# A change to a kernel

A Trainium2 kernel in Tile for eight cores. Each change is traced through the code before it is run; then its result is given, and at the end why.

## The inputs

From the reference program:

~~~python
D_MODEL = 1024
BATCH = 1
SEQ = 1024
DEPTH = 1
CTX_LEN = 256
GRID_W = 64
D_MIX = 1024
HEAD_DIM = 64
N_Q_HEADS = 8
N_KV_HEADS = 2
Q_PER_KV = N_Q_HEADS // N_KV_HEADS
D_ATTN = N_Q_HEADS * HEAD_DIM
D_KV = N_KV_HEADS * HEAD_DIM
N_GM_GROUPS = 8
GM_GROUP_DIM = 64
D_GM = N_GM_GROUPS * GM_GROUP_DIM
CHUNK = 128
Q_BLOCK = 128
D_IN = D_ATTN + 2 * D_KV + 2 * D_GM
ROPE_THETA = 10000.0
N_EXPERTS = 16
CAPACITY_FACTOR = 2
EXPERT_FF = 2048
EPS = 1e-6
kernel_name = "hybrid_gqa_gmlp_ecmoe_dit_layer"
_drawn_inputs = setup_float32
def setup_float32(seed: int = 0) -> dict:
    key = jax.random.key(0)
    ks = jax.random.split(key, 21)
    f32 = jnp.float32
    L = DEPTH
    def nrm(k, shape, s):
        return jax.random.normal(k, shape, f32) * s
    return {
        "x": nrm(ks[0], (BATCH, SEQ, D_MODEL), 1.0),
        "c": nrm(ks[1], (BATCH, D_MODEL), 1.0),
        "ctx": nrm(ks[2], (BATCH, CTX_LEN, D_MODEL), 1.0),
        "c_ctx": nrm(ks[3], (D_MODEL,), 1.0),
        "w_mod": nrm(ks[4], (L, D_MODEL, 6 * D_MODEL), D_MODEL ** -0.5),
        "b_mod": nrm(ks[5], (L, 6 * D_MODEL), 0.02),
        "g_mix": 1.0 + nrm(ks[6], (L, D_MODEL), 0.02),
        "g_ffn": 1.0 + nrm(ks[7], (L, D_MODEL), 0.02),
        "w_in": nrm(ks[8], (L, D_MODEL, D_IN), D_MODEL ** -0.5),
        "q_gain": 1.0 + nrm(ks[9], (L, HEAD_DIM), 0.02),
        "k_gain": 1.0 + nrm(ks[10], (L, HEAD_DIM), 0.02),
        "v_gain": 1.0 + nrm(ks[11], (L, D_GM), 0.02),
        "w_s": nrm(ks[12], (L, N_GM_GROUPS, CHUNK, CHUNK), CHUNK ** -0.5),
        "b_s": 1.0 + nrm(ks[13], (L, N_GM_GROUPS, CHUNK), 0.02),
        "w_out": nrm(ks[14], (L, D_MIX, D_MODEL), D_MIX ** -0.5),
        "w_router": nrm(ks[15], (L, D_MODEL, N_EXPERTS), D_MODEL ** -0.5),
        "w1": nrm(ks[16], (L, N_EXPERTS, D_MODEL, EXPERT_FF), D_MODEL ** -0.5),
        "w3": nrm(ks[17], (L, N_EXPERTS, D_MODEL, EXPERT_FF), D_MODEL ** -0.5),
        "w2": nrm(ks[18], (L, N_EXPERTS, EXPERT_FF, D_MODEL), EXPERT_FF ** -0.5),
        "g_final": 1.0 + nrm(ks[19], (D_MODEL,), 0.02),
    }
def setup_float32(seed=0):
    import zlib
    import numpy as np
    out = dict(_drawn_inputs(seed))
    spreads = {}
    factors = {'ctx': 4.481,
     'g_mix': 2.947,
     'g_ffn': 2.778,
     'q_gain': 8.0,
     'k_gain': 8.0,
     'v_gain': 4.111,
     'b_s': 3.405,
     'g_final': 2.832}
    for name, (base, spread) in spreads.items():
        noise = np.random.default_rng([zlib.crc32(name.encode()), seed]).standard_normal(out[name].shape)
        drawn = base * np.exp(spread * noise) if base else spread * noise
        out[name] = __import__('jax').numpy.asarray(drawn.astype(out[name].dtype))
    for name, factor in factors.items():
        out[name] = (out[name] * factor).astype(out[name].dtype)
    return out
def setup_inputs():
    return {k: jnp.asarray(v).astype(jnp.bfloat16) for k, v in setup_float32(0).items()}
~~~

## The kernel

This version passes the check below. Parts that the changes do not touch are left out, as marked.

~~~python
import numpy as np
from concourse import mybir
import concourse.bass as bass
from concourse.libnrt import PhysicalAddress
from concourse.replica_groups import logical_to_physical_core_id
from concourse.kernels.custom_comms.operand import get_peer_info
ALL = ("core_a", "core_b", "hbm")
G = [list(range(8))]
def input_shard_spec():
    return {
        "x": (None, ALL, None),
        "ctx": (None, ALL, None),
        "c": (None, ALL),
        "c_ctx": (ALL,),
        "w_mod": (None, ALL, None),
        "w1": (None, ALL, None, None),
        "w3": (None, ALL, None, None),
        "w2": (None, ALL, None, None),
    }
def _tables():
    p = np.arange(128)
    cf = np.zeros((128, 384), np.float32)
# ... lines 23 to 34 left out
def kernel(tc, ins, outs):
    nc = tc.nc
    bf, f16, f32 = mybir.dt.bfloat16, mybir.dt.float16, mybir.dt.float32
    A, Op = mybir.ActivationFunctionType, mybir.AluOpType
    X = mybir.AxisListType.X
    V, S, P, T, SP = nc.vector, nc.scalar, nc.gpsimd, nc.tensor, nc.sync
    EPS = 1e-6
# ... lines 42 to 47 left out
    sel_d = nc.inline_tensor(sel_np, name="sel_tab")
    def bc(ap, shape):
        return ap.to_broadcast(shape)
    with (
# ... lines 52 to 54 left out
    ):
        SYNC = mybir.DependencyInfo(mybir.DependencyClass.Sync, mybir.DependencyReason.DATA)
        gate = [None]
        def load(out, in_):
            i = SP.dma_start(out=out, in_=in_)
            if gate[0] is not None:
                tc.add_manual_dep(i.ins, gate[0].ins.name, SYNC, reason="pace")
                gate[0] = None
        def view(t, shape, off=0):
            v = t[:, off : off + int(np.prod(shape[1:]))]
            if len(shape) == 3:
                v = v.rearrange("p (a b) -> p a b", a=shape[1])
            return v
        def chunk(src, shape, name):
            v = view(ring.tile([128, 4096], bf, name=name, tag="w"), shape)
            load(v, src)
            return v
        def win(a, b):
            return ins["w_in"][0].rearrange("(t p) n -> p t n", p=128)[:, :, a:b]
        early = tc.sbuf_pool(name="early", bufs=1)
        ep = early.__enter__()
        x = ep.tile([128, 1024], bf, name="x", tag="x")
        cx = ep.tile([32, 1024], bf, name="cx", tag="cx")
        vec = ep.tile([72, 128], bf, name="vec")
        cT = ep.tile([128, 2], bf, name="cT")
        cf = cst.tile([128, 384], f32, name="cf")
# ... lines 81 to 83 left out
        wt0 = ring.tile([128, 4096], bf, name="wt0", tag="w")
# ... lines 85 to 94 left out
        kg = ep.tile([128, 64], bf, name="kg")
        load(kg[:], ins["k_gain"][0].partition_broadcast(128))
        qg = ep.tile([128, 64], bf, name="qg")
        vg = ep.tile([128, 512], bf, name="vg")
        ws = ep.tile([128, 8, 128], bf, name="ws")
        wr = cst.tile([128, 8, 16], bf, name="wr")
        gfin = cst.tile([128, 1024], bf, name="gfin")
        sel32 = cst.tile([6, 256], f32, name="sel32")
# ... lines 103 to 116 left out
        def prefetch(n):
            for _ in range(n):
                if todo:
                    src, shape, name = todo.pop(0)
                    ready[name] = chunk(src, shape, name)
        def prefetch_into(buf, n, lo=0):
            for i in range(lo, lo + n):
                src, shape, name = todo.pop(0)
                ready[name] = view(buf, shape, i * 4096)
                load(ready[name], src)
        mA9 = cst.tile([128, 9, 32], f32, name="mA")
        mA = mA9[:, 0:8]
        mB = cst.tile([128, 8, 32], f32, name="mB")
        KT = ep.tile([128, 8, 320], f16, name="KT")
        VT = ep.tile([128, 8, 64], bf, name="VT")
        VA = ep.tile([128, 8, 256], bf, name="VA")
        aS = cst.tile([128, 8, 2], f32, name="aS")
        rows = cst.tile([6, 8, 128], bf, name="rows")
        h2a = cst.tile([128, 8, 1024], bf, name="h2a")
        c1 = tc.collective(replica_groups=G, shared_outs=[mA] + [t[:] for t in (mB, KT, VT, VA, aS, rows, h2a)], sems=8)
        cc = c1.__enter__()
        def bcast(i, dst, src, pat=None, re=None):
            if re is not None:
                inc = cc.remote_dma_broadcast_einops(dst, src, remote_sem=cc.sems[i], rearrange=re)
            else:
                inc = cc.remote_dma_broadcast_einops(dst, src, remote_sem=cc.sems[i], repeat=pat)
            trig = cc.last_trigger
            cc.wait_inc(cc.sems[i], inc, acquire=[dst])
            return trig
        warm0 = cst.tile([128, 2], f32, name="warm0")
        V.memset(warm0[:], 0.0)
        S.activation(warm0[:, 0:1], warm0[:, 1:2], A.Exp)
        zb4 = cst.tile([128, 512], bf, name="zb4")
        zb = zb4[:, 0:128]
        V.memset(zb4[:], 0.0)
        ssx = ep.tile([128, 2], f32, name="ssx")
        V.memset(ssx[:], 1.0)
        ones32 = cst.tile([128, 128], f32, name="ones32")
        P.memset(ones32[:], 1.0)
        onesb = cst.tile([128, 1], bf, name="onesb")
        P.memset(onesb[:], 1.0)
        pio = cst.tile([128, 1], mybir.dt.int32, name="pio")
        P.iota(pio[:], pattern=[[0, 1]], base=0, channel_multiplier=1)
        tok = cst.tile([128, 8, 2], bf, name="tok")
        mh = cst.tile([128, 16], f32, name="mh")
        P.memset(mh[:], -0.5)
        pid = nc.gpsimd.partition_id()
        rt = ep.tile([128, 128], f32, name="rt")
        P.dma_start(out=rt[:], in_=rt_d[bass.ds(pid * 128, 128), :])
        hh = ep.tile([128, 8, 256], f16, name="hh", tag="hh")
        hl = ep.tile([128, 8, 256], f16, name="hl", tag="hl")
        ident32, mask2 = cf[:, 0:128], cf[:, 128:256]
        identb = cst.tile([128, 128], bf, name="identb")
        identh = cst.tile([128, 128], f16, name="identh")
        iotab = cst.tile([128, 128], bf, name="iotab")
        def rstd(pool, ss, n, d, name, c2=1.0):
            m = ss.shape[0]
            t = pool.tile([m, n], f32, name=name + "_ms")
            V.tensor_scalar(t[:], ss, c2 / d, c2 * EPS, op0=Op.mult, op1=Op.add)
            r = pool.tile([m, n], f32, name=name + "_rs")
            P.tensor_tensor(r[:], t[:], mh[0:m, 0:n], op=Op.pow)
            return r
        def split3(dst, src, tmp_pool, name, shape):
            r1 = tmp_pool.tile(shape, f32, name=name + "r1")
            V.tensor_copy(dst[0], src)
            V.tensor_tensor(r1[:], src, dst[0], op=Op.subtract)
            V.tensor_copy(dst[1], r1[:])
            V.tensor_tensor(dst[2], r1[:], dst[1], op=Op.subtract)
        p0 = tc.psum_pool(name="ps0", bufs=1)
        ps0 = p0.__enter__()
        def psT(name, shape, dt):
            return ps0.tile(shape, dt, name=name, tag="T", bufs=4)
        def warm(n):
            wj = ps0.tile([128, 512], f32, name="wj", tag="kvx")
            for _ in range(n):
                T.matmul(wj[:], lhsT=zb[:], rhs=zb4[:], start=True, stop=True)
        warm(8)
        se = ep.tile([128, 2], f32, name="se")
        sr = ep.tile([128, 2], f32, name="sr")
        sl = ep.tile([128, 2], f32, name="sl")
        c6 = ep.tile([128, 2, 3], bf, name="c6")
        S.activation(se[:], cT[:], A.Exp, scale=-1.0)
        V.tensor_scalar(se[:], se[:], 1.0, None, op0=Op.add)
        V.reciprocal(sr[:], se[:])
# ... lines 201 to 203 left out
        for j in range(16):
            mm = T.matmul(mpA[:, j, :], lhsT=wmA[:, j * 128 : j * 128 + 128], rhs=c6[:].rearrange("p a b -> p (a b)"), start=True, stop=True)
        junk = ep.tile([128, 1024], f32, name="junk", tag="j4")
        xs = ep.tile([128, 1024], f32, name="xs", tag="xs")
        cxs = ep.tile([32, 1024], f32, name="cxs", tag="cxs")
        S.activation(junk[:], x[:], A.Square, accum_out=ssx[:, 0:1])
        rsx = rstd(ep, ssx[:, 0:1], 1, 1024.0, "rsx")
        mAs = ep.tile([128, 32], f32, name="mAs")
# ... lines 212 to 214 left out
        w_q = view(ring.tile([128, 4096], bf, name="w_q", tag="w"), [128, 8, 512])
# ... lines 216 to 222 left out
        wmB = chunk(ins["w_mod"][0, :, 2048:6144], [128, 4096], "wmB")
        S.copy(identb[:], ident32)
        V.tensor_scalar(xs[:, 0:512], x[:, 0:512], rsx[:, 0:1], None, op0=Op.mult)
        S.activation(xs[:, 512:1024], x[:, 512:1024], A.Copy, scale=rsx[:, 0:1])
        warm(2)
        vps = psT("vps", [128, 72], bf)
        T.transpose(vps[:], vec[:], identb[0:72, 0:72])
        vT = cst.tile([128, 72], f32, name="vT")
        S.copy(vT[:], vps[:])
        S.copy(mA9[:, 8].rearrange("p (j v) -> p j v", v=2), bc(vT[:, 0:16].unsqueeze(2), [128, 16, 2]))
        S.activation(junk[0:32, :], cx[:], A.Square, accum_out=ssx[0:32, 1:2])
        xtp = [psT(f"xtp{hf}", [128, 4, 128], f32) for hf in range(2)]
        for t in range(8):
            T.transpose(xtp[t % 2][:, t // 2, :], xs[:, t * 128 : t * 128 + 128], ident32)
        bmod, gmix, gffn, bsT = vT[:, 0:48], vT[:, 48:56], vT[:, 56:64], vT[:, 64:72]
        def rope_tab(g, name):
            cc_ = ep.tile([128, 64], f32, name=name + "C")
            ss_ = ep.tile([128, 64], f32, name=name + "S")
            P.tensor_tensor(cc_[:], rt[:, 0:64], g[:], op=Op.mult)
            P.tensor_tensor(ss_[:, 0:32], rt[:, 64:96], g[:, 32:64], op=Op.mult)
            P.tensor_tensor(ss_[:, 32:64], rt[:, 96:128], g[:, 0:32], op=Op.mult)
            return cc_, ss_
        warm(4)
        mAr = ep.tile([128, 16, 2], f32, name="mAr")
        V.tensor_reduce(mAr[:].rearrange("p j v -> p (j v)"), mA9[:].rearrange("p r f -> p f r"), axis=X, op=Op.add)
        a1 = ep.tile([128, 8, 2], f32, name="a1")
        V.scalar_tensor_tensor(a1[:], mAr[:, 8:16, :], 1.0, bc(gmix.unsqueeze(2), [128, 8, 2]), op0=Op.add, op1=Op.mult)
        rsc = rstd(ep, ssx[:, 1:2], 1, 1024.0, "rsc")
        P.tensor_scalar(cxs[:], cx[:], rsc[0:32, 0:1], None, op0=Op.mult)
        kC, kS = rope_tab(kg, "k")
        P.tensor_copy(identh[:], ident32)
        h32 = ep.tile([128, 8, 160], f32, name="h32", tag="xn")
        for dst in (hh, h32):
            for t in range(0, 8, 2):
                V.tensor_scalar(dst[:, t, 0:128], xtp[0][:, t // 2, :], a1[:, t, 0:1], mAr[:, t, 0:1], op0=Op.mult, op1=Op.add)
                S.activation(dst[:, t + 1, 0:128], xtp[1][:, t // 2, :], A.Identity, scale=a1[:, t + 1, 0:1], bias=mAr[:, t + 1, 0:1])
        for c in (slice(0, 4), slice(4, 8)):
            V.tensor_tensor(hl[:, c, 0:128], h32[:, c, 0:128], hh[:, c, 0:128], op=Op.subtract)
        def proj(out, w, c0, ks_=(0, 1), ts=range(8)):
            for k in ks_:
                hx = (hh, hl)[k]
                for t in ts:
                    T.matmul(out, lhsT=hx[:, t, c0 : c0 + 128], rhs=w[:, t, :], start=(k == 0 and t == 0), stop=(k == 1 and t == 7))
        kvl = ps0.tile([128, 256], f32, name="kvl", tag="kvl")
        kvx = ps0.tile([64, 256], f32, name="kvx", tag="kvx")
        qp = ps0.tile([128, 512], f32, name="qp", tag="qp")
# ... lines 269 to 274 left out
        proj(qp[:], w_q, 0, (1,), range(4))
        V.tensor_tensor(h32[:, :, 128:160], ctp[:], bc(a1[:, :, 1:2], [128, 8, 32]), op=Op.mult)
        V.tensor_tensor(h32[:, :, 128:160], h32[:, :, 128:160], bc(mAr[:, 0:8, 1:2], [128, 8, 32]), op=Op.add)
        S.copy(hh[:, :, 128:160], h32[:, :, 128:160])
        V.tensor_tensor(hh[:, :, 160:192], h32[:, :, 128:160], hh[:, :, 128:160], op=Op.subtract)
# ... lines 280 to 282 left out
        ks = ep.tile([128, 2, 2, 128], f16, name="ks")
        vs = ep.tile([128, 2, 2, 128], bf, name="vs")
        kxs = ep.tile([32, 2, 256], f32, name="kxs", tag="gmx")
        kxl, kx = kxs[:, 0], kxs[:, 1]
        def heads(a):
            return a.rearrange("p (h d) -> p h d", h=2)
        def k_norm(src, m, name):
            sq = ep.tile([m, 2, 64], f32, name=name + "sq")
            ss = ep.tile([m, 2], f32, name=name + "ss")
            for h in range(2):
                S.activation(sq[:, h], src[:, h], A.Square, accum_out=ss[:, h : h + 1])
            return rstd(ep, ss[:], 2, 64.0, name)
        k0 = heads(kvl[:, 0:128])
        r0 = k_norm(k0, 128, "k0")
        t0 = ep.tile([128, 2, 64], f32, name="k0t1")
        t2 = ep.tile([128, 2, 64], f32, name="k0t2")
# ... lines 299 to 312 left out
        t1 = ep.tile([32, 2, 64], f32, name="k1t1")
# ... lines 314 to 319 left out
        VC = ep.tile([128, 2, 2, 128], bf, name="VC")
        VTc = ep.tile([128, 2, 256], bf, name="VTc")
        qs = ep.tile([128, 2, 8, 2, 64], f16, name="qs", tag="q4")
        qT = ep.tile([128, 2, 8, 128], f16, name="qT", tag="t4")
        qsrc = [qp[:, hf * 256 : hf * 256 + 256].rearrange("p (h d) -> p h d", h=4) for hf in range(2)]
        qsq = ep.tile([128, 2, 4, 64], f32, name="qsq", tag="qsq")
        qt1 = ep.tile([128, 2, 4, 64], f32, name="qt1")
        qt2 = ep.tile([128, 2, 4, 64], f32, name="qt2", tag="qt2")
        qss = ep.tile([128, 2, 4], f32, name="qss")
# ... lines 329 to 334 left out
        up = ps0.tile([128, 512], f32, name="up", tag="up")
# ... lines 336 to 344 left out
        kts = ep.tile([128, 320], f16, name="kts")
        vts = ep.tile([128, 64], bf, name="vts")
# ... lines 347 to 349 left out
        def q_rot(hf):
            V.tensor_tensor(qt1[:, hf], qsrc[hf], bc(qC[:].unsqueeze(1), [128, 4, 64]), op=Op.mult)
            V.tensor_tensor(qt2[:, hf, :, 0:32], qsrc[hf][:, :, 32:64], bc(qS[:, 0:32].unsqueeze(1), [128, 4, 32]), op=Op.mult)
            V.tensor_tensor(qt2[:, hf, :, 32:64], qsrc[hf][:, :, 0:32], bc(qS[:, 32:64].unsqueeze(1), [128, 4, 32]), op=Op.mult)
            V.tensor_tensor(qt1[:, hf], qt1[:, hf], qt2[:, hf], op=Op.add)
        def q_scale(hf):
            V.tensor_tensor(qt1[:, hf], qt1[:, hf], bc(qrs[hf][:].unsqueeze(2), [128, 4, 64]), op=Op.mult)
            S.copy(qs[:, 0, hf * 4 : hf * 4 + 4], bc(qt1[:, hf].unsqueeze(2), [128, 4, 2, 64]))
        def q_lo(hf):
            h4 = slice(hf * 4, hf * 4 + 4)
            V.tensor_tensor(qs[:, 1, h4], bc(qt1[:, hf].unsqueeze(2), [128, 4, 2, 64]), qs[:, 0, h4], op=Op.subtract)
        def q_trans(hf):
            for k in range(2):
                qtp = psT(f"qtp{hf}{k}", [128, 4, 128], f16)
                for h in range(4):
                    T.transpose(qtp[:, h, :], qs[:, k, hf * 4 + h].rearrange("p a d -> p (a d)"), identh[:])
                (S.copy if k == 0 and hf == 0 else V.tensor_copy)(qT[:, k, hf * 4 : hf * 4 + 4], qtp[:])
        bcast(1, KT[:], kts[:], "R p f -> S p R f")
        bcast(2, VT[:], vts[:], "R p f -> S p R f")
# ... lines 369 to 382 left out
        q_lo(1)
        proj(up[:], w_u, 0, (1,), range(5, 8))
        ug = ep.tile([128, 512], f32, name="ug")
        vgl = ep.tile([128, 512], f32, name="vgl", tag="cx")
        S.activation(ug[:], up[:], A.Gelu)
        vp = ps0.tile([128, 512], f32, name="vp", tag="kvl")
        proj(vp[:], w_v, 0, (0,))
# ... lines 390 to 394 left out
        ssv = ep.tile([128, 1], f32, name="ssv")
        junk2 = ep.tile([128, 512], f32, name="junk2", tag="j4")
        S.activation(junk2[:], vgl[:], A.Square, accum_out=ssv[:])
        S.activation(warm0[:, 0:1], warm0[:, 1:2], A.Exp)
        mBs = ep.tile([128, 32], f32, name="mBs")
        wsT = ep.tile([128, 8, 128], bf, name="wsT")
        xT = ep.tile([128, 8, 128], bf, name="xT", tag="xs")
        P.tensor_copy(VTc[:].rearrange("p z (r k) -> p z r k", r=8), VT[:].rearrange("p r (z k) -> p z r k", z=2))
        p0.__exit__(None, None, None)
        p1_ = tc.psum_pool(name="ps1", bufs=1, reuse_waits="tile")
        ps = p1_.__enter__()
        def psS(name):
            return ps.tile([128, 3, 512], f32, name=name, tag="S", bufs=2)
        def psA(name, shape, dt):
            return ps.tile(shape, dt, name=name, tag="A")
        vn = ep.tile([128, 512], f32, name="vn", tag="cxs")
        vv = ep.tile([128, 2, 512], bf, name="vv")
        rsv = []
        def gm_norm():
            P.tensor_scalar(vn[:], vgl[:], rsv[0][:, 0:1], None, op0=Op.mult)
            P.tensor_tensor(vn[:], vn[:], vg[:], op=Op.mult)
            P.tensor_copy(vv[:, 0], vn[:])
            P.tensor_tensor(vv[:, 1], vn[:], vv[:, 0], op=Op.subtract)
        gmx = ep.tile([128, 512], f32, name="gmx", tag="gmx")
        mhl = ep.tile([128, 2, 1024], bf, name="mhl", tag="q4")
        mT = ep.tile([128, 8, 2, 128], bf, name="mT")
        def gm_mix():
            mixp = psA("mixp", [128, 8, 64], f32)
            for g in range(8):
                for k in range(2):
                    T.matmul(mixp[:, g, :], lhsT=wsT[:, g, :], rhs=vv[:, k, g * 64 : g * 64 + 64], start=(k == 0), stop=(k == 1))
            return mixp
        def gm_mix2(mixp):
            S.copy(gmx[:], mixp[:].rearrange("p g d -> p (g d)"))
            P.tensor_tensor(gmx[:].rearrange("p (g d) -> p g d", g=8), gmx[:].rearrange("p (g d) -> p g d", g=8), bc(bsT.unsqueeze(2), [128, 8, 64]), op=Op.add)
            P.tensor_tensor(gmx[:], gmx[:], ug[:], op=Op.mult)
            P.tensor_copy(mhl[:, 0, 512:1024], gmx[:])
            P.tensor_tensor(mhl[:, 1, 512:1024], gmx[:], mhl[:, 0, 512:1024], op=Op.subtract)
        def mix_T(k0, k1, ev, pre=None):
            mtp = pre if pre is not None else psA(f"mtp{k0}", [128, 4, 2, 128], bf)
            for k in range(k0, k1):
                for z in range(2):
                    T.transpose(mtp[:, k - k0, z, :], mhl[:, z, k * 128 : k * 128 + 128], identb[:])
            if ev is not None:
                ev(mT[:, k0:k1], mtp[:, 0 : k1 - k0])
        mBr = cst.tile([128, 32], f32, name="mBr")
        gt1, sh2, sc2, gt2 = (mBr[:, k * 8 : k * 8 + 8] for k in range(4))
        a2 = cst.tile([128, 8], f32, name="a2")
        wr2f = ep.tile([128, 8, 16], f32, name="wr2f", tag="qsq")
        s2 = ep.tile([128, 2, 8], f16, name="s2", tag="qt2")
        brow = cst.tile([128, 16], f32, name="brow")
        rws = cst.tile([128, 1024], f32, name="rws")
        c3 = cst.tile([128, 2, 8], bf, name="c3")
        def ada_b():
            V.tensor_reduce(mBr[:], mB[:].rearrange("p r f -> p f r"), axis=X, op=Op.add)
            P.tensor_tensor(mBr[:], mBr[:], bmod[:, 16:48], op=Op.add)
            P.tensor_copy(s2[:, 0], sh2)
            P.tensor_tensor(s2[:, 1], sh2, s2[:, 0], op=Op.subtract)
            P.tensor_scalar(a2[:], sc2, 1.0, None, op0=Op.add)
            P.tensor_tensor(a2[:], a2[:], gffn, op=Op.mult)
            P.tensor_tensor(wr2f[:], wr[:], bc(a2[:].unsqueeze(2), [128, 8, 16]), op=Op.mult)
            P.tensor_copy(c3[:, 0], gt2)
            P.tensor_tensor(c3[:, 1], gt2, c3[:, 0], op=Op.subtract)
        def ada_b2(xbp):
            blp = yps[1][:, 2, 0:16]
            for t in range(8):
                for z in range(2):
                    T.matmul(blp, lhsT=bc(s2[:, z, t : t + 1], [128, 128]), rhs=wr[:, t, :], start=(t == 0 and z == 0), stop=(t == 7 and z == 1))
            V.tensor_copy(xT[:], xbp)
            V.tensor_copy(brow[:], blp)
        KTv = KT[:].rearrange("p r (g k) -> p r g k", g=2)
        VAv = VA[:].rearrange("p r (z g d) -> p r z g d", z=2, g=2)
        VCv = VC[:].rearrange("p t z (g d) -> p t z g d", g=2)
        aw = tc.sbuf_pool(name="attw", bufs=4)
        wp = aw.__enter__()
        hd = [dict() for _ in range(8)]
        def scores(h):
            d, g = hd[h], h // 4
            d["S"] = psS(f"s{h}")
            d["f"] = d["S"][:].rearrange("p a b -> p (a b)")[:, 0:1280]
            for b in range(3):
                if b < 2:
                    ov, kv = d["S"][:, b, :].rearrange("p (r k) -> p r k", r=4), KTv[:, b * 4 : b * 4 + 4, g, 0:128]
                else:
                    ov, kv = d["S"][:, 2, 0:256].rearrange("p (r k) -> p r k", r=8), KTv[:, :, g, 128:160]
                for z in range(2):
                    T.matmul(ov, lhsT=qT[:, z, h, :], rhs=kv, start=(z == 0), stop=(z == 1))
            d["mx"] = wp.tile([128, 1], f32, name="mx")
            V.tensor_reduce(d["mx"][:], d["f"], axis=X, op=Op.max, negate=True)
        def expo(h):
            d = hd[h]
            d["pr"] = ep.tile([128, 1280], f16, name=f"pr{h}", tag=("xn", "hl")[h % 2])
            d["sm"] = wp.tile([128, 2], f32, name="sm")
            S.activation(d["pr"][:], d["f"], A.Exp, bias=d["mx"][:, 0:1], accum_out=d["sm"][:, 0:1])
        def trans_a(h):
            d = hd[h]
            pa = psA("pta", [128, 8, 128], f16)
            for r in range(8):
                T.transpose(pa[:, r, :], d["pr"][:, r * 128 : r * 128 + 128], identh[:])
            n = 0 if h == 0 else 3
            if n:
                S.copy(d["pt"][:, 0:n, :], pa[:, 0:n])
            V.tensor_copy(d["pt"][:, n:8, :], pa[:, n:8])
        def trans_b(h):
            d = hd[h]
            pb = d["S"][:, 2, 256:384].bitcast(f16).rearrange("p (a b) -> p a b", a=2)
            d["pt"] = ep.tile([128, 10, 128], f16, name=f"pt{h}", tag=("j4", "pt", "pt2")[h % 3])
            for r in range(2):
                T.transpose(pb[:, r, :], d["pr"][:, 1024 + r * 128 : 1152 + r * 128], identh[:])
            (V.tensor_copy if h == 0 else S.copy)(d["pt"][:, 8:10, :], pb)
        def pv(h):
            d, g = hd[h], h // 4
            V.reciprocal(d["sm"][:, 1:2], d["sm"][:, 0:1])
            op_ = ps.tile([128, 64], f32, name="op", tag="B")
            for kt in range(10):
                for z in range(2):
                    v_ = VAv[:, kt, z, g, :] if kt < 8 else VCv[:, kt - 8, z, g, :]
                    T.matmul(op_[:], lhsT=d["pt"][:, kt, :], rhs=v_, start=(kt == 0 and z == 0), stop=(kt == 9 and z == 1))
            c = slice(h * 64, h * 64 + 64)
            V.tensor_scalar(mhl[:, 0, c], op_[:], d["sm"][:, 1:2], None, op0=Op.mult)
            V.scalar_tensor_tensor(mhl[:, 1, c], op_[:], d["sm"][:, 1:2], mhl[:, 0, c], op0=Op.mult, op1=Op.subtract)
        xl = ep.tile([128, 8, 128], f32, name="xl")
        xsq = ep.tile([128, 8, 128], f32, name="xsq", tag="hh")
        YB = ((0, 4), (4, 6), (6, 8))
        def w_out(part, ks, last):
            a_, b_ = YB[part]
            for dt_ in range(a_, b_):
                for k in ks:
                    for z in range(2):
                        T.matmul(yp[part][:, dt_ - a_, :], lhsT=w_o[dt_ // 4][:, k, (dt_ % 4) * 128 : (dt_ % 4) * 128 + 128], rhs=mT[:, k, z], start=False, stop=last and z == 1, skip_group_check=True)
        def vc_T():
            vcp = psA("vcp", [128, 2, 2, 128], bf)
            for tt in range(2):
                for z in range(2):
                    T.transpose(vcp[:, tt, z, :], VTc[:, z, tt * 128 : tt * 128 + 128], identb[:])
            S.copy(VC[:], vcp[:])
        def filler():
            wsp = ps.tile([128, 8, 128], bf, name="wsp", tag="B")
            for g in range(8):
                T.transpose(wsp[:, g, :], ws[:, g, :], identb[:])
            mpB = psA("mpB", [128, 32, 3], f32)
            for j in range(32):
                T.matmul(mpB[:, j, :], lhsT=wmB[:, j * 128 : j * 128 + 128], rhs=c6[:, 0, :], start=True, stop=True)
            V.tensor_reduce(mBs[:], mpB[:], axis=X, op=Op.add)
            gate[0] = bcast(4, mB[:], mBs[:], "R p f -> S p R f")
            return wsp
        def x_T():
            xbp = yps[1][:, 1, :].bitcast(bf).rearrange("p (t k) -> p t k", t=8)
            for t in range(8):
                T.transpose(xbp[:, t, :], x[:, t * 128 : t * 128 + 128], identb[:])
            return xbp
        yps, yp = {}, {}
        def y_init(part):
            a_, b_ = YB[part]
            yps[part] = psS(f"yp{part}") if part < 2 else ps.tile([128, 1, 512], f32, name="yp2", tag="B")
            w = (b_ - a_) * 128
            yp[part] = yps[part][:, 0, 0:w].rearrange("p (b c) -> p b c", c=128)
            T.matmul(yps[part][:, 0, 0:w], lhsT=zb[:], rhs=zb4[:, 0:w], start=True, stop=False, skip_group_check=True)
        scores(0)
        rsv.append(rstd(ep, ssv[:], 1, 512.0, "rsv"))
# ... lines 555 to 565 left out
        for i in range(8):
# ... lines 567 to 573 left out
            if i == 5:
                y_init(0)
                mtp4 = yps[0][:, 2, :].bitcast(bf).rearrange("p (a z k) -> p a z k", a=4, z=2)
                mix_T(4, 8, None, mtp4)
            if i == 7:
                w_out(0, (4, 5, 6, 7), False)
                y_init(1)
                xbp = x_T()
                ada_b2(xbp)
                mix_T(0, 3, S.copy)
            if i + 3 < 8:
                scores(i + 3)
            if i == 1:
                mixp = gm_mix()
            if i == 3:
# ... lines 589 to 591 left out
            if i == 5:
                V.tensor_copy(mT[:, 4:8], mtp4)
        w_out(1, (4, 5, 6, 7), False)
        y_init(2)
        w_out(2, (4, 5, 6, 7), False)
        mix_T(3, 4, S.copy)
        w_out(0, range(0, 3), False)
        w_out(0, (3,), True)
        w_out(1, range(0, 4), True)
        prefetch(2)
        xln = cst.tile([128, 1024], f32, name="xln")
        ss2 = ep.tile([128, 6], f32, name="ss2")
        jx = ep.tile([128, 1024], f32, name="jx", tag="xn")
        lgp = yps[0][:, 2, 0:16]
        xps = [psA("xps0", [128, 512], f32)[:], yps[1][:, 1, :]]
        for part, (a_, b_) in enumerate(YB):
            for dt_ in range(a_, b_):
                V.scalar_tensor_tensor(xl[:, dt_, :], yp[part][:, dt_ - a_, :], gt1[:, dt_ : dt_ + 1], xT[:, dt_, :], op0=Op.mult, op1=Op.add)
            hf, c0, c1_ = a_ // 4, a_ * 128, b_ * 128
            for k in range(a_, b_):
                T.transpose(xps[hf][:, (k % 4) * 128 : (k % 4) * 128 + 128], xl[:, k, :], ident32)
            S.activation(jx[:, c0:c1_], xps[hf][:, c0 - hf * 512 : c1_ - hf * 512], A.Square, accum_out=ss2[:, part : part + 1])
            if part == 0:
                w_out(2, range(0, 4), True)
            for k in ((), (0, 1, 2), range(3, 8))[part]:
                T.matmul(lgp, lhsT=xl[:, k, :], rhs=wr2f[:, k, :], start=(k == 0), stop=(k == 7))
# ... lines 618 to 622 left out
        sel6 = cst.tile([6, 256], bf, name="sel6")
        V.tensor_copy(sel6[:], sel32[:])
        V.tensor_copy(iotab[:], cf[:, 256:384])
        ramp = cst.tile([128, 8], bf, name="ramp")
# ... lines 627 to 629 left out
        h2 = cst.tile([128, 1024], bf, name="h2")
        lg = ep.tile([128, 16], f32, name="lg")
        V.scalar_tensor_tensor(lg[:], lgp, rs2[:, 0:1], brow[:], op0=Op.mult, op1=Op.add)
        S.activation(h2[:, 0:256], xps[0][:, 0:256], A.Copy, scale=rs2[:, 0:1])
        lm = ep.tile([128, 2], f32, name="lm")
        V.tensor_reduce(lm[:, 0:1], lg[:], axis=X, op=Op.max, negate=True)
        aff = ep.tile([128, 16], f32, name="aff")
# ... lines 637 to 639 left out
        afs = ps.tile([128, 512], f32, name="afs", tag="B")
        def wrm(n):
            for _ in range(n):
                T.matmul(afs[:, 256:512], lhsT=zb[:], rhs=zb4[:, 0:256], start=True, stop=True)
        def wrm2(n):
            for _ in range(n):
                T.matmul(wj[:], lhsT=zb[:], rhs=zb4[:], start=True, stop=True)
# ... lines 647 to 651 left out
        lr = ep.tile([128, 1], f32, name="lr")
        V.reciprocal(lr[:], lm[:, 1:2])
        affn = cst.tile([128, 16], f32, name="affn")
        P.tensor_scalar(affn[:], aff[:], lr[:, 0:1], None, op0=Op.mult)
        af3 = ep.tile([128, 16, 3], bf, name="af3")
        V.tensor_scalar(af3[:, :, 0], aff[:], lr[:, 0:1], None, op0=Op.mult)
        afr1 = ep.tile([128, 16], f32, name="afr1")
# ... lines 659 to 663 left out
        afr = cst.tile([48, 128], bf, name="afr")
        V.tensor_copy(afr[:], afp)
        wrm(4)
        i5 = cc.remote_dma_broadcast_einops(rows[:], afr[:], remote_sem=cc.sems[5], rearrange="R (S a) f -> S a R f")
        i5 += cc.remote_dma_broadcast_einops(aS[:], affn[:], remote_sem=cc.sems[5], rearrange="R p (S f) -> S p R f")
        cc.wait_inc(cc.sems[5], i5, acquire=[rows[:], aS[:]])
        bcast(6, h2a[:, :, 0:256], h2[:, 0:256], "R p f -> S p R f")
        bcast(7, h2a[:, :, 256:1024], h2[:, 256:1024], "R p f -> S p R f")
# ... lines 672 to 674 left out
        for n in range(2):
            S.copy(rws[:, n * 512 : n * 512 + 512], yps[0][:, n, :])
        p1_.__exit__(None, None, None)
        p2 = tc.psum_pool(name="ps2", bufs=8, reuse_waits="tile")
        ps2 = p2.__enter__()
        def bank(name, shape, dt=f32):
            return ps2.tile(shape, dt, name=name, tag="b")
# ... lines 682 to 685 left out
        w2pool = tc.sbuf_pool(name="work", bufs=2, reuse_waits="tile")
        wk = w2pool.__enter__()
        yeA = lp.tile([128, 8, 2, 1024], bf, name="yeA")
        prefetch_into(yeA[:].rearrange("p r e f -> p (r e f)"), 2)
# ... lines 690 to 692 left out
        rkA = lp.tile([128, 8, 2], f32, name="rkA")
        rowSM = lp.tile([128, 2, 2, 1024], f32, name="rowSM", tag="o16")
        rowS, rowM = rowSM[:, 0], rowSM[:, 1]
        gts = lp.tile([128, 1], f32, name="gts")
        rank = lp.tile([128, 8, 2], f32, name="rank")
        oh = lp.tile([128, 2, 8, 128], bf, name="oh", tag="oh")
        xe = lp.tile([128, 2, 8, 128], bf, name="xe", tag="xe")
        rkp = [bank(f"rkp{e}", [128, 8]) for e in range(2)]
        for e in range(2):
            T.matmul(rkp[e][:], lhsT=bc(onesb[:], [128, 128]), rhs=ramp[:], start=True, stop=False, skip_group_check=True)
        wj = bank("wj", [128, 512])
        rsum = lp.tile([128, 2, 8], f32, name="rsum")
        bj = lp.tile([128, 1024], bf, name="bj", tag="ye")
        V.memset(rsum[:], 0.0)
        rwv = bank("rwv", [128, 4, 128])
        T.matmul(rwv[:], lhsT=sel6[:, 0:128], rhs=rows[:, 4:8, :], start=True, stop=True)
        for e in range(2):
            for hf in (1, 0):
                rwp = bank(f"rwp{e}{hf}", [128, 4, 128])
                T.matmul(rwp[:], lhsT=sel6[:, e * 128 : e * 128 + 128], rhs=rows[:, hf * 4 : hf * 4 + 4, :], start=True, stop=True)
                S.copy(rowS[:, e, hf * 512 : hf * 512 + 512], rwp[:].rearrange("p a b -> p (a b)"))
        def cnt(e, B, ts, last=False, off=0):
            for t in ts:
                T.matmul(rkp[e][:, t : t + 1], lhsT=B[:, (t - off) * 128 : (t - off) * 128 + 128], rhs=onesb[:], start=False, stop=last, skip_group_check=True)
        BD = [lp.tile([128, 1024], bf, name=f"BD{e}", tag=f"BD{e}") for e in range(2)]
        def diag(e):
            P.tensor_tensor(rowM[:, e].rearrange("p (t k) -> p t k", t=8), rowS[:, e].rearrange("p (t k) -> p t k", t=8), bc(mask2.unsqueeze(1), [128, 8, 128]), op=Op.mult)
        def diag2(e):
            V.tensor_tensor(BD[e][:].rearrange("p (t k) -> p t k", t=8), rowM[:, e].rearrange("p (t k) -> p t k", t=8), bc(aS[:, :, e : e + 1], [128, 8, 128]), op=Op.is_lt)
        BJ = {}
        def compare(e, js):
            for J in js:
                if J == 7:
                    continue
                B = wk.tile([128, 896 - J * 128], bf, name=f"B{J}", bufs=1)
                BJ[e, J] = B
                c = slice(J * 128 + 128, 1024)
                if J >= 3:
                    src = rwv[:].rearrange("p a b -> p (a b)") if e == 0 and J == 3 else rwv[:].rearrange("p a b -> p (a b)")[:, 128:512] if e == 0 and J == 4 else rowS[:, e, c]
                    V.tensor_scalar(B[:], src, aS[:, J, e : e + 1], None, op0=Op.is_le, op1=Op.add, accum_out=rsum[:, e, J : J + 1])
                else:
                    V.tensor_scalar(B[:], rowS[:, e, c], aS[:, J, e : e + 1], None, op0=Op.is_le)
                    S.activation(bj[:, c], B[:], A.Copy, accum_out=rsum[:, e, J : J + 1])
        def count(e, js):
            for J in js:
                if J < 7:
                    cnt(e, BJ[e, J], range(J + 1, 8), off=J + 1)
        def onehot(e):
            diag2(e)
            if e == 0:
                wrm2(3)
            cnt(e, BD[e], range(8), True)
            if e == 0:
                wrm2(3)
            V.tensor_tensor(rank[:, :, e], rkp[e][:], rsum[:, e], op=Op.subtract)
            for t in range(8):
                V.tensor_scalar(oh[:, e, t, :], iotab[:], rank[:, t, e : e + 1], None, op0=Op.is_equal)
        def gather_rows(e):
            idp = bank("idp", [128, 2])
            for t in range(8):
                T.matmul(idp[:], lhsT=oh[:, e, t, :], rhs=tok[:, t, :], start=(t == 0), stop=(t == 7))
            ids = lp.tile([128, 2], f32, name="ids")
            V.tensor_copy(ids[:], idp[:])
            idu = lp.tile([128, 1], mybir.dt.uint32, name="idu")
            V.scalar_tensor_tensor(idu[:], ids[:, 0:1], 128.0, ids[:, 1:2], op0=Op.mult, op1=Op.add)
            xg = lp.tile([128, 1024], bf, name="xg", tag="BD0")
            P.indirect_dma_start(xg[:], None, h2d[:, :], bass.IndirectOffsetOnAxis(idu[:, 0:1], 0))
            return xg, P.memset(gts[:], 0.0)
        def gather_T(e, xg):
            for z in range(2):
                xep = bank(f"xep{e}{z}", [128, 4, 128], bf)
                for d_ in range(4):
                    T.transpose(xep[:, d_, :], xg[:, (z * 4 + d_) * 128 : (z * 4 + d_) * 128 + 128], identb[:])
                for d_ in range(z * 4, z * 4 + 4):
                    if z == 0:
                        S.activation(xe[:, e, d_, :], xep[:, d_ % 4, :], A.Identity, scale=a2[:, d_ : d_ + 1], bias=sh2[:, d_ : d_ + 1])
                    else:
                        V.tensor_scalar(xe[:, e, d_, :], xep[:, d_ % 4, :], a2[:, d_ : d_ + 1], sh2[:, d_ : d_ + 1], op0=Op.mult, op1=Op.add)
        def gather(e, mid=None):
            for d_ in range(8):
                xep = bank(f"xep{e}{d_}", [128, 128])
                for t in range(8):
                    if e == 0 and d_ == 0:
                        T.matmul(wj[:, 0:128], lhsT=zb[:], rhs=zb4[:, 0:128], start=True, stop=True)
                    T.matmul(xep[:], lhsT=h2a[:, t, d_ * 128 : d_ * 128 + 128], rhs=oh[:, e, t, :], start=(t == 0), stop=(t == 7))
                if d_ % 2 == 0:
                    S.activation(xe[:, e, d_, :], xep[:], A.Identity, scale=a2[:, d_ : d_ + 1], bias=sh2[:, d_ : d_ + 1])
                else:
                    V.tensor_scalar(xe[:, e, d_, :], xep[:], a2[:, d_ : d_ + 1], sh2[:, d_ : d_ + 1], op0=Op.mult, op1=Op.add)
                if mid is not None:
                    mid(d_)
        diag(0)
        diag(1)
        wrm2(9)
        for J in (3, 4, 0, 1, 2, 5, 6):
            compare(0, [J])
            count(0, [J])
        onehot(0)
        c1.__exit__(None, None, None)
        c2 = tc.collective(replica_groups=G, shared_outs=[rkA[:]], sems=1)
        cc = c2.__enter__()
        gather(0)
        ye = lp.tile([128, 2, 1024], bf, name="ye")
        hid = lp.tile([128, 2, 16, 128], bf, name="hid")
        ST = lp.tile([128, 16, 128], bf, name="ST")
        ogs = {}
        def build_og(r4):
            ogs[r4] = wk.tile([128, 4, 128], bf, name="og", bufs=1)
            for i in range(4):
                r = r4 * 4 + i
                V.tensor_scalar(ogs[r4][:, i, :], iotab[:], rkA[:, r // 2, r % 2 : r % 2 + 1], affn[:, r : r + 1], op0=Op.is_equal, op1=Op.mult)
        def build_ST(r4):
            stp = bank(f"stp{r4}", [128, 4, 128], bf)
            for i in range(4):
                T.transpose(stp[:, i, :], ogs[r4][:, i, :], identb[:])
            S.copy(ST[:, r4 * 4 : r4 * 4 + 4, :], stp[:])
        for e in range(2):
            for q in range(4):
# ... lines 811 to 813 left out
                for w_, p_ in ((w1c, p1), (w3c, p3)):
                    for f in range(4):
                        at = (e, q, 0 if p_ is p1 else 1, f)
                        compare(1, {(0, 0, 0, 0): (0, 1, 2), (0, 0, 0, 2): (3,), (0, 0, 1, 0): (4, 5), (0, 0, 1, 2): (6,)}.get(at, ()))
                        for k in range(8) if at not in ((0, 0, 0, 0), (0, 0, 1, 0)) else range(7 - 7 * at[2]):
                            T.matmul(p_[:, f, :], lhsT=w_[:, k, f * 128 : f * 128 + 128], rhs=xe[:, e, k, :], start=(k == 0), stop=(k == 7))
                        if at == (0, 0, 0, 0):
                            for k in range(7):
                                T.matmul(p3[:, 0, :], lhsT=w3c[:, k, 0:128], rhs=xe[:, e, k, :], start=(k == 0), stop=False)
                            T.matmul(p1[:, 0, :], lhsT=w1c[:, 7, 0:128], rhs=xe[:, e, 7, :], start=False, stop=True)
                            T.matmul(p3[:, 0, :], lhsT=w3c[:, 7, 0:128], rhs=xe[:, e, 7, :], start=False, stop=True)
                        count(1, {(0, 0, 1, 0): (0, 1), (0, 0, 1, 2): (2, 3), (0, 1, 0, 1): (4, 5), (0, 1, 0, 3): (6,)}.get(at, ()))
                        if at == (0, 1, 1, 0):
                            onehot(1)
                            bcast(0, rkA[:], rank[:].rearrange("p t e -> p (t e)"), re="R p (S f) -> S p R f")
                        if e == 0 and q == 2 and p_ is p1 and f == 1:
                            xg, gate[0] = gather_rows(1)
# ... lines 831 to 833 left out
                sg = wk.tile([128, 512], f32, name="sg")
# ... lines 835 to 857 left out
            if e == 0:
                c2.__exit__(None, None, None)
                outA = lp.tile([128, 8, 1024], bf, name="outA", tag="o16")
                ssA = lp.tile([128, 8], f32, name="ssA")
# ... lines 862 to 864 left out
        y = lp.tile([128, 1024], f32, name="y", tag="oh")
        yg = lp.tile([128, 1024], bf, name="yg", tag="xe")
        ssy = lp.tile([128, 4], f32, name="ssy")
        pieces = [(0, 512), (512, 896), (896, 1024)]
        ap_ = [bank(f"acc{n}", [128, 512]) for n in range(3)]
        def combine(e, n):
            a_, b_ = pieces[n]
            for R_ in range(8):
                T.matmul(ap_[n][:, 0 : b_ - a_], lhsT=ST[:, R_ * 2 + e, :], rhs=yeA[:, R_, e, a_:b_], start=(e == 0 and R_ == 0), stop=(e == 1 and R_ == 7))
        for n in range(3):
            combine(0, n)
        jk = wk.tile([128, 512], f32, name="jk", tag="sg")
        for n, (a_, b_) in enumerate(pieces):
# ... lines 878 to 884 left out
        msy = lp.tile([128, 2], f32, name="msy")
# ... lines 886 to 891 left out
        for arm in tc.SwitchCoreId([mybir.EngineType.Pool, mybir.EngineType.SP, mybir.EngineType.DVE]):
# ... lines 893 to 895 left out
                def halves(r, yr, sc):
                    for c in (slice(0, 512), slice(512, 1024)):
                        V.tensor_scalar(outA[:, r, c], yr[:, c], sc, None, op0=Op.mult)
                        SP.dma_start(out=rows_out[:, r, c], in_=outA[:, r, c])
                def finish(rs):
                    for r in rs:
                        V.tensor_scalar(outA[:, r], outA[:, r], ssA[:, r : r + 1], None, op0=Op.mult)
                    lo, n, st = rs[0], len(rs), (rs[1] - rs[0] if len(rs) > 1 else 1)
                    sl = slice(lo, lo + st * (n - 1) + 1, st)
                    SP.dma_start(out=rows_out[:, sl], in_=outA[:, sl])
# ... lines 906 to 918 left out
            else:
                peer = get_peer_info(arm.pa, PhysicalAddress.from_phys(head, node_id=arm.node_id_4))
                gi = [i for i, g in enumerate(groups) if me in g][0]
                def send(dst, src):
                    cc.remote_dma(dst, src, remote_sem=cc.sems[2 + gi], pid=peer.peer_pid, routing_id=peer.peer_routing_id, dma_engine_mask=peer.peer_dma_mask)
                for a_, b_ in pieces:
# ... lines 925 to 932 left out
~~~

## The check

Each version is built for the chip and then run in the instruction-level simulator with its race detector on. The run must end, and the outputs must be finite and agree with the reference within bounds. A version can fail by a data race, a semaphore race, a deadlock, NaN or inf, wrong values, a read of memory that it has not written, or a refusal by the build. The simulator fills memory that was never written with NaN and refuses most reads of bytes that still belong to an earlier tile. Tile gives a tile its slot at its first write; tiles of one tag take their slots in the order in which the code first writes them, while other ready work may be reordered; a deadlock over slots is found when the kernel is built.

## Change 1, to the kernel above

~~~diff
--- before.py
+++ after.py
@@ -231,6 +231,9 @@
         S.copy(vT[:], vps[:])
         S.copy(mA9[:, 8].rearrange("p (j v) -> p j v", v=2), bc(vT[:, 0:16].unsqueeze(2), [128, 16, 2]))
         S.activation(junk[0:32, :], cx[:], A.Square, accum_out=ssx[0:32, 1:2])
+        xbp = ps0.tile([128, 8, 128], bf, name="xbp", tag="up")
+        for t in range(8):
+            T.transpose(xbp[:, t, :], x[:, t * 128 : t * 128 + 128], identb[:])
         xtp = [psT(f"xtp{hf}", [128, 4, 128], f32) for hf in range(2)]
         for t in range(8):
             T.transpose(xtp[t % 2][:, t // 2, :], xs[:, t * 128 : t * 128 + 128], ident32)
@@ -258,6 +261,8 @@
                 S.activation(dst[:, t + 1, 0:128], xtp[1][:, t // 2, :], A.Identity, scale=a1[:, t + 1, 0:1], bias=mAr[:, t + 1, 0:1])
         for c in (slice(0, 4), slice(4, 8)):
             V.tensor_tensor(hl[:, c, 0:128], h32[:, c, 0:128], hh[:, c, 0:128], op=Op.subtract)
+        xT = ep.tile([128, 8, 128], bf, name="xT", tag="xs")
+        V.tensor_copy(xT[:], xbp[:])
         def proj(out, w, c0, ks_=(0, 1), ts=range(8)):
             for k in ks_:
                 hx = (hh, hl)[k]
@@ -398,7 +403,6 @@
         S.activation(warm0[:, 0:1], warm0[:, 1:2], A.Exp)
         mBs = ep.tile([128, 32], f32, name="mBs")
         wsT = ep.tile([128, 8, 128], bf, name="wsT")
-        xT = ep.tile([128, 8, 128], bf, name="xT", tag="xs")
         P.tensor_copy(VTc[:].rearrange("p z (r k) -> p z r k", r=8), VT[:].rearrange("p r (z k) -> p z r k", z=2))
         p0.__exit__(None, None, None)
         p1_ = tc.psum_pool(name="ps1", bufs=1, reuse_waits="tile")
@@ -455,12 +459,11 @@
             P.tensor_tensor(wr2f[:], wr[:], bc(a2[:].unsqueeze(2), [128, 8, 16]), op=Op.mult)
             P.tensor_copy(c3[:, 0], gt2)
             P.tensor_tensor(c3[:, 1], gt2, c3[:, 0], op=Op.subtract)
-        def ada_b2(xbp):
+        def ada_b2():
             blp = yps[1][:, 2, 0:16]
             for t in range(8):
                 for z in range(2):
                     T.matmul(blp, lhsT=bc(s2[:, z, t : t + 1], [128, 128]), rhs=wr[:, t, :], start=(t == 0 and z == 0), stop=(t == 7 and z == 1))
-            V.tensor_copy(xT[:], xbp)
             V.tensor_copy(brow[:], blp)
         KTv = KT[:].rearrange("p r (g k) -> p r g k", g=2)
         VAv = VA[:].rearrange("p r (z g d) -> p r z g d", z=2, g=2)
@@ -538,11 +541,6 @@
             V.tensor_reduce(mBs[:], mpB[:], axis=X, op=Op.add)
             gate[0] = bcast(4, mB[:], mBs[:], "R p f -> S p R f")
             return wsp
-        def x_T():
-            xbp = yps[1][:, 1, :].bitcast(bf).rearrange("p (t k) -> p t k", t=8)
-            for t in range(8):
-                T.transpose(xbp[:, t, :], x[:, t * 128 : t * 128 + 128], identb[:])
-            return xbp
         yps, yp = {}, {}
         def y_init(part):
             a_, b_ = YB[part]
@@ -578,8 +576,7 @@
             if i == 7:
                 w_out(0, (4, 5, 6, 7), False)
                 y_init(1)
-                xbp = x_T()
-                ada_b2(xbp)
+                ada_b2()
                 mix_T(0, 3, S.copy)
             if i + 3 < 8:
                 scores(i + 3)
@@ -717,8 +714,9 @@
         BD = [lp.tile([128, 1024], bf, name=f"BD{e}", tag=f"BD{e}") for e in range(2)]
         def diag(e):
             P.tensor_tensor(rowM[:, e].rearrange("p (t k) -> p t k", t=8), rowS[:, e].rearrange("p (t k) -> p t k", t=8), bc(mask2.unsqueeze(1), [128, 8, 128]), op=Op.mult)
-        def diag2(e):
-            V.tensor_tensor(BD[e][:].rearrange("p (t k) -> p t k", t=8), rowM[:, e].rearrange("p (t k) -> p t k", t=8), bc(aS[:, :, e : e + 1], [128, 8, 128]), op=Op.is_lt)
+        def diag2(e, eng, a_, b_):
+            c = slice(a_ * 128, b_ * 128)
+            eng.tensor_tensor(BD[e][:, c].rearrange("p (t k) -> p t k", k=128), rowM[:, e, c].rearrange("p (t k) -> p t k", k=128), bc(aS[:, a_:b_, e : e + 1], [128, b_ - a_, 128]), op=Op.is_lt)
         BJ = {}
         def compare(e, js):
             for J in js:
@@ -727,7 +725,7 @@
                 B = wk.tile([128, 896 - J * 128], bf, name=f"B{J}", bufs=1)
                 BJ[e, J] = B
                 c = slice(J * 128 + 128, 1024)
-                if J >= 3:
+                if J >= 3 or (e == 0 and J == 2):
                     src = rwv[:].rearrange("p a b -> p (a b)") if e == 0 and J == 3 else rwv[:].rearrange("p a b -> p (a b)")[:, 128:512] if e == 0 and J == 4 else rowS[:, e, c]
                     V.tensor_scalar(B[:], src, aS[:, J, e : e + 1], None, op0=Op.is_le, op1=Op.add, accum_out=rsum[:, e, J : J + 1])
                 else:
@@ -738,15 +736,18 @@
                 if J < 7:
                     cnt(e, BJ[e, J], range(J + 1, 8), off=J + 1)
         def onehot(e):
-            diag2(e)
             if e == 0:
+                diag2(e, P, 5, 8)
+                diag2(e, V, 0, 5)
                 wrm2(3)
+            else:
+                diag2(e, V, 0, 8)
             cnt(e, BD[e], range(8), True)
             if e == 0:
                 wrm2(3)
             V.tensor_tensor(rank[:, :, e], rkp[e][:], rsum[:, e], op=Op.subtract)
             for t in range(8):
-                V.tensor_scalar(oh[:, e, t, :], iotab[:], rank[:, t, e : e + 1], None, op0=Op.is_equal)
+                (P if e == 0 and t >= 6 else V).tensor_scalar(oh[:, e, t, :], iotab[:], rank[:, t, e : e + 1], None, op0=Op.is_equal)
         def gather_rows(e):
             idp = bank("idp", [128, 2])
             for t in range(8):
@@ -782,12 +783,12 @@
                 if mid is not None:
                     mid(d_)
         diag(0)
-        diag(1)
         wrm2(9)
         for J in (3, 4, 0, 1, 2, 5, 6):
             compare(0, [J])
             count(0, [J])
         onehot(0)
+        diag(1)
         c1.__exit__(None, None, None)
         c2 = tc.collective(replica_groups=G, shared_outs=[rkA[:]], sems=1)
         cc = c2.__enter__()
~~~

### Trace

1. The hunks, in order.
 - a: new PSUM tile `xbp` [128,8,128] bf16 in `ps0`, tag `up`; eight transposes of `x`.
 - b: `xT` (pool `ep`, tag `xs`) is allocated early and copied from `xbp` after the `hl` subtractions.
 - c: the old `xT` allocation goes.
 - d: `ada_b2` loses its argument and its `xT` copy.
 - e: `x_T`, which wrote `yps[1][:, 1, :]`, goes.
 - f: the call at `i == 7` changes.
 - g: `diag2` takes an engine and a block range.
 - h: `compare` for e=0, J=2 uses the accumulator form.
 - i: `onehot(0)` splits `diag2` and the `oh` writes between P and V.
 - j: `diag(1)` moves behind `onehot(0)`.

2. Size and place of `xbp`. Per partition 8*128*2 = 2048 B, one bank. Printed tags of `ps0` are `T` (4 bufs), `kvl`, `kvx`, `qp`, `up`: 4+4 = 8 banks. The later `up` tile is 512*4 = 2048 B, so the slot does not grow and no ninth bank is asked for.

3. Who writes the operands? `identb` comes from `S.copy(identb[:], ident32)`, above the `vps` transpose, itself above the new loop. `x` is already read by the Square and by the `xs` scaling. Trip t=0 writes `xbp[:, 0, :]` from `x[:, 0:128]`, bytes 0-255; t=4 bytes 1024-1279; t=7 bytes 1792-2047. All 128 token partitions are used, and input and output are both bf16. The Trainium skill's PSUM page says a 2-byte transpose writes aligned pairs where runs are even and 4-byte aligned: 128 elements at multiples of 256 B satisfy that. It also clears the bank's bits and never accumulates; nothing accumulates in this bank while `xbp` owns it.

4. Can the `up` slot cycle? `xbp` is last read by `V.tensor_copy(xT[:], xbp[:])`. The printed next holder, `up`, is allocated afterwards, and its `proj` writes wait for that copy. Whether `mpA` holds `up` before is in a left-out line; its matmuls and the `mAs` lines precede `xbp` in the code. The copy needs only the eight transposes and the SBUF slot, neither of which needs the later tile `up`. No printed cycle exists.

5. The SBUF slot `xs`. `xs` is 4096 B f32, `xT` is 2048 B, so it fits. Last printed readers of `xs` are the eight `xtp` transposes, before the copy. Does another tile of tag `xs` lie between? None is printed; `junk`, `cxs`, `h32`, `vgl`, `vn` use other tags. The copy waits for `xtp` transposes already on PE, which wait for V and S scalings earlier in the code. It closes by the release of `xs`.

6. Values of `xT`. Formerly it held the transpose of block t of `x`; it holds the same now. Nothing printed writes `x` in between. Its reader is `V.scalar_tensor_tensor(xl[:, dt_, :], yp..., gt1..., xT[:, dt_, :])`, with one PSUM tensor and one SBUF tensor. `xT` stays live until dt_=7; the `ep` space was reserved for tag `xs` anyway.

7. Removal from `yps[1]`. Bank 1 is now first written by `xps[1]` transposes: parts 1 and 2, k=4,5 then 6,7, columns 0-255 then 256-511. Does a read precede a write? The Square for part 1 reads c0-512 = 0 to 256, written by k=4,5; part 2 reads 256 to 512, written by k=6,7. `lgp` lies in `yps[0]`. `y_init(1)` touches bank 0 and `blp` bank 2. No read lands on unwritten bank-1 bytes. `ada_b2()` keeps `brow`, its other output, and both call and definition have no parameter. The wait from `x_T` transposes to the V copy disappears along with both its ends.

8. `diag2` shapes. P call (5,8): c = 640:1024, view [128,3,128]; `aS[:, 5:8, 0:1]` broadcasts to [128,3,128]. V call (0,5): c = 0:640, five blocks, `aS[:, 0:5]`. For e=1: 0:1024, eight blocks. Together for e=0 blocks 0-7 are written once each. `cnt(0, BD[0], range(8), True)` at t=0 reads columns 0:128, at t=4 512:640 from V, at t=5 640:768 and at t=7 896:1024 from P: all written.

9. Are P's operands legal? `rowM` f32, `aS` f32, and `BD` bf16 are all SBUF; GpSimd touches no PSUM here. P wrote `rowM[:, 0]` in `diag(0)`. The skill warns that consecutive Pool instructions are no barrier between different cores; here each partition reads its own partition, and the tile dependency is recorded besides. `aS` is acquired through `cc.wait_inc(cc.sems[5], i5, acquire=[rows[:], aS[:]])`, and P's read stands before `c1.__exit__`. The skill does not list comparison operations for GpSimd; an elementwise tensor operation in fp32 gives 0 or 1, exact in bf16.

10. `oh` on P for t=6,7: input `iotab` bf16 SBUF, scalar `rank[:, t, 0:1]` f32 SBUF, output bf16 SBUF. The PSUM read `rkp[e][:]` stays on V in the subtraction. Columns t=0..5 come from V, t=6,7 from P; `gather(0)` reads all eight slices and gets a dependency on both engines. The indices 0..127 are exact in bf16 and ranks are small integers in f32, so equality is unchanged. P and V may block each other at the shared port pair, which costs time only.

11. Cycle between P and V? P order: diag(0), diag2 blocks 5-7, `oh` 6 and 7, diag(1). `oh` 6 waits for `rank`, V; `rank` waits for PE's `cnt`; `cnt` waits for P's diag2, which lies ahead of `oh` on P. The chain only points backward. A scheduler that places diag(1) earlier is also harmless.

12. `compare(0,[2])`: c = 384:1024, 640 columns; B is 896-256 = 640. The source is neither J==3 nor J==4, so it is `rowS[:, 0, c]`, written whole by the two S copies. The accumulator gives the sum of is_le results into `rsum[:, 0, 2]`, at most 640, exact in f32. Before, S summed the same 0/1 values. `V.memset(rsum[:], 0.0)` precedes it. J=0 and 1 keep the S path; for e=1 J=2 also keeps S, and `bj` is still written there. `count(0,[2])` reads B2 over J 3..7 with off=3, columns 0 to 640.

13. `diag(1)` after `onehot(0)`: it reads `rowS[:, 1]`, filled before the compares, and writes `rowM[:, 1]`. Its reader `diag2(1, V, 0, 8)` runs at (0,1,1,0), later. Does `outA`, tag `o16`, overtake it? That tile comes at the end of e=0, after `diag2(1)` and compares of e=1, and its first write waits for release of `rowSM`. `rowSM` is not a collective output, so crossing `c1.__exit__` is no matter. `xg`, tag `BD0`, is written after both writers and the `cnt` readers of `BD[0]`.

14. Weighing. The riskiest new access is the early write of `xT` into the `xs` slot, closed by the `xtp` transposes preceding the `V.tensor_copy`; next the P/V split of `BD[0]` and `oh`, closed by disjoint complete ranges and backward-pointing waits. Remaining doubt is an unseen holder of `up` or `xs`, and comparison operations on P. The forecast is a pass.

Verdict before the run: it passes the check (chance of passing: 87 in 100).

### Result

The version was refused by the build.

~~~text
AssertionError: tensor_tensor on nc.gpsimd: is_lt with in0 dt.float32, in1 dt.float32 and out dt.bfloat16 has no Pool-engine datapath: with a floating-point out the Pool engine runs only pow, or add, subtract and mult on floating-point inputs (neuron-cc: NCC_IBIR766 "the Pool engine only supports pow/add/subtract/mult for float TensorTensor", or NCC_IXCG966 / NCC_IXCG083 when in0 is a 32- or 64-bit integer); use nc.vector.tensor_tensor
~~~

## Trying a fix

The message refuses a `tensor_tensor` on `nc.gpsimd` with `is_lt`, both inputs float32 and out bfloat16: for a floating-point out, Pool's two-tensor form runs only pow, add, subtract and mult. Only `diag2(e, P, 5, 8)` matches. It passes `P` as `eng`; `rowM` and `aS` are f32 and `BD[e]` is bf16. The change set this off by sending blocks 5 to 7 to Pool. The repair must produce these three blocks without a two-tensor comparison on Pool. Each block compares with one value per partition, `aS[:, t, e : e + 1]`, so `tensor_scalar` computes the same and keeps the split. Moving them to V would drop that share. The other printed Pool comparison, `is_equal` for `oh`, is already `tensor_scalar`, a form that the message does not name.

~~~diff
--- before.py
+++ after.py
@@ -738,5 +738,7 @@
         def onehot(e):
             if e == 0:
-                diag2(e, P, 5, 8)
+                for t in range(5, 8):
+                    c = slice(t * 128, t * 128 + 128)
+                    P.tensor_scalar(BD[e][:, c], rowM[:, e, c], aS[:, t, e : e + 1], None, op0=Op.is_lt)
                 diag2(e, V, 0, 5)
                 wrm2(3)
~~~

No two-tensor comparison is left on Pool. The three calls write columns 640 to 1023 of `BD[0]`, V writes 0 to 639, and the values are unchanged. The space is the same, and each Pool wait still points backward. The main risk is that the build also refuses comparisons in Pool's `tensor_scalar`, which would hit `oh` too; a smaller one is an unseen holder of `up` or `xs`. A pass is more likely than not. Chance of passing: 77 in 100.

The patched version passed the check.

The run confirms that the build accepts the Pool `tensor_scalar` comparisons, both `is_lt` for blocks 5 to 7 and `is_equal` for `oh`, and that the outputs agree with the reference; the patched version was not run on a chip. The patch cures the fault for the check. It keeps the split between Pool and V and gives up only the single Pool call, which becomes three. No other printed place needs mending.

## Why change 1 failed

The rule comes from the message and concerns the two-tensor form on Pool: with a floating-point output it runs only `pow`, `add`, `subtract` and `mult`, and so no comparison. The form decides, since the run accepted the same comparison with a per-partition scalar. Before the change, `diag2` put it on V, and every printed `P.tensor_tensor` used `mult`, `add`, `subtract` or `pow`. Shapes, slots and waits play no part.

On a chip. The build refuses this version, so no program exists and nothing reaches a chip.

The trace in hindsight. Step 9 went wrong. It asked whether P's operands are legal, and answered: "The skill does not list comparison operations for GpSimd; an elementwise tensor operation in fp32 gives 0 or 1, exact in bf16." That settles the value the operation would give and assumes that the engine has the operation. Memory and dtype were checked, but not whether this instruction form has that operation on Pool. Step 14 listed the point as remaining doubt and still forecast a pass, which the verdict put at 87 in 100.

The printed code gave a warning. Before the change, `is_lt`, `is_le` and `is_equal` stand only on `V`, and `diag(0)` on P and `diag2` on V split one computation at that point. This is a hint and no proof, and for `tensor_scalar` it would have misled.

Step 10 leaves out the same question for `is_equal` on P. There it did no harm: the patched version keeps those lines and passed. The block ranges in step 8, the 640 columns in step 12 and the bank count of step 2 recount correctly.

To carry over. When a change moves an elementwise instruction to the Pool engine, check the operation code together with the instruction form and its input and output dtypes, besides memory and shape. A `tensor_tensor` comparison with f32 inputs and a bf16 output is refused there; where the second operand is one value per partition, a `tensor_scalar` comparison was accepted.
